# A change to a kernel

A Trainium2 kernel in Tile. Each change is traced through the code before it is run; then its result is given, and at the end why.

## The inputs

From the reference program:

~~~python
D_MODEL = 1024
BATCH = 1
SEQ = 256
DEPTH = 1
MLA_HEADS = 8
MLA_NOPE = 64
MLA_ROPE = 32
MLA_QK = MLA_NOPE + MLA_ROPE
MLA_V = 64
MLA_W = MLA_HEADS * MLA_V
MLA_Q_RANK = 256
MLA_KV_RANK = 128
ROPE_THETA = 10000.0
Q_BLOCK = 128
RWKV_HEADS = 8
RWKV_N = 64
RWKV_W = RWKV_HEADS * RWKV_N
DECAY_LORA = 64
AAA_LORA = 64
GATE_LORA = 128
MIX_W = MLA_W + RWKV_W
MLA_IN = MLA_Q_RANK + MLA_KV_RANK + MLA_ROPE
RWKV_IN = 3 * RWKV_W + DECAY_LORA + AAA_LORA + GATE_LORA
IN_W = MLA_IN + RWKV_IN
N_GROUPS = 4
EXPERTS_PER_GROUP = 8
N_EXPERTS = N_GROUPS * EXPERTS_PER_GROUP
TOP_K = 2
D_EXPERT = 256
NORM_EPS = 1e-6
LNX_EPS = 64e-5
DEPTH_2 = 2
D_PLE = 256
D_POOL = 512
D_CONV = D_MODEL - D_POOL
POOL_WINDOWS = (2, 4, 8, 16)
N_POOL_GROUPS = len(POOL_WINDOWS)
POOL_GROUP_DIM = D_POOL // N_POOL_GROUPS
CONV_WIDTH = 31
D_IN_PROJ = D_POOL + 2 * D_CONV
D_FF_DENSE = 2816
N_EXPERTS_2 = 8
D_FF_EXPERT = 3584
N_DENSE = (DEPTH_2 + 1) // 2
N_MOE = DEPTH_2 // 2
LN_EPS = 1e-5
def setup_inputs(seed=0):
    out = dict(first_inputs(seed))
    for name, value in second_inputs(seed + 1).items():
        if name != "x":
            out[name + "_2"] = value
    return out
def setup_inputs(seed=0):
    import zlib
    import numpy as np
    out = dict(_drawn_inputs(seed))
    spreads = {}
    factors = {'g_cq': 39.512,
     'rw_k_k': 44.671,
     'rw_k_a': 3.895,
     'rw_lnx_g': 7.944,
     'rw_lnx_b': 34.814,
     'b_group': 39.959,
     'b_expert': 22.173,
     'pool_scale_2': 5.848,
     'conv_b_2': 6.229,
     'conv_ln_g_2': 21.887,
     'conv_ln_b_2': 24.998,
     'g_kn': 16.512,
     'g_ckv': 3.293,
     'g_qn': 3.153,
     'g_mla_out': 6.902,
     'g_ffn': 4.526}
    for name, (base, spread) in spreads.items():
        noise = np.random.default_rng([zlib.crc32(name.encode()), seed]).standard_normal(out[name].shape)
        drawn = base * np.exp(spread * noise) if base else spread * noise
        out[name] = __import__('jax').numpy.asarray(drawn.astype(out[name].dtype))
    for name, factor in factors.items():
        out[name] = (out[name] * factor).astype(out[name].dtype)
    return out
~~~

## The kernel

This version passes the check below. Parts that the changes do not touch are left out, as marked.

~~~python
import math
from contextlib import ExitStack
import concourse.bass as bass
import concourse.tile as tile
from concourse import mybir
from concourse.masks import make_identity
F32 = mybir.dt.float32
F32R = mybir.dt.float32r
I32 = mybir.dt.int32
U32 = mybir.dt.uint32
AF = mybir.ActivationFunctionType
ALU = mybir.AluOpType
AX = mybir.AxisListType
PSUM = bass.MemoryType.PSUM
ADD, SUB, MUL = ALU.add, ALU.subtract, ALU.mult
MAX, MIN, EQ = ALU.max, ALU.min, ALU.is_equal
P = 128
D = 1024
KC = D // P
NT = 2
TOK = 256
# ... lines 22 to 27 left out
class Kern:
# ... lines 29 to 35 left out
    def psum(self, ctx, bufs=8, name="ps"):
        return ctx.enter_context(self.tc.tile_pool(name=name, bufs=bufs, space=PSUM))
    def ps(self, pool=None):
        return (pool or self.ps_pool).tile([P, 512], F32, tag="ps", name=self.nm("ps"))
# ... lines 40 to 49 left out
        self.one = self.c([P, 1])
        nc.vector.memset(self.one, 1.0)
        self.ident = self.c([P, P])
# ... lines 53 to 58 left out
    def stream_pools(self, ctx, raw=6, split=3, side="left"):
        tc = self.tc
        self.raw = ctx.enter_context(tc.tile_pool(name="raw", bufs=raw, reuse_waits="tile", side=side))
        self.spl = ctx.enter_context(tc.tile_pool(name="spl", bufs=split, reuse_waits="tile", side=side))
    def load(self, src, kc, n, room=None, queue=None, parts=1):
        r = self.t(self.raw, [P, kc, n], F32, tag="raw") if room is None else room.rearrange("p (k n) -> p k n", k=kc)
        for i in range(parts):
            o = (slice(None), slice(i * kc // parts, (i + 1) * kc // parts))
            self.loaded = (queue or self.nc.sync).dma_start(r[o], src.rearrange("(k p) n -> p k n", p=P)[o]).ins
        return r
    def split(self, src, shape=None, hi=None, lo=None, parts=1, engine=None):
        nc = self.nc
        if hi is None:
            shape = shape or list(src.shape)
            hi = self.t(self.spl, shape, F32R, tag="whi")
            lo = self.t(self.spl, shape, F32R, tag="wlo")
        parts = min(parts, src.shape[1]) if len(src.shape) > 2 else 1
        n = src.shape[1] // parts
        for i in range(parts):
            o = (slice(None), slice(i * n, (i + 1) * n))
            self.last = [nc.scalar.activation(hi[o], src[o], AF.Copy).ins,
                         (engine or nc.vector).tensor_tensor(lo[o], src[o], hi[o], op=SUB).ins]
        return hi, lo
    def behind(self, after):
        ctx = ExitStack()
        for i in after or ():
            ctx.enter_context(self.tc.issue_after(i))
        return ctx
    def mm3(self, out, a, b, first, last):
# ... lines 88 to 90 left out
        return mm(out, a[1], b[0], start=False, stop=last).ins
    def warm(self, func, after=None):
# ... lines 93 to 95 left out
    def columns(self, pool, items, tmp):
# ... lines 97 to 99 left out
        for name, ap in items:
            n = ap.shape[0]
            if rows + n > P:
                groups.append((group, rows))
                group, rows = [], 0
            group.append((name, ap, rows, n))
            rows += n
        groups.append((group, rows))
        for group, rows in groups:
            st = self.t(tmp, [P, P], F32, tag="colst", bufs=3)
# ... lines 110 to 112 left out
            nc.tensor.transpose(ps[:, :rows], st[:rows, :], self.ident[:rows, :rows])
# ... lines 114 to 118 left out
    def rstd(self, pool, ss, n, eps, shape=None):
# ... lines 120 to 123 left out
        self.root = nc.scalar.activation(v, v, AF.Sqrt).ins
        return v
    def transpose_rows(self, rows, hi, lo, col=None, bias=None, full=None):
        nc = self.nc
        for c in range(KC):
            ps = self.ps()
            for t in range(NT):
                nc.tensor.transpose(ps[:, t * P:(t + 1) * P], rows[t][:, c * P:(c + 1) * P], self.ident)
# ... lines 132 to 135 left out
            else:
                g = col[:, c:c + 1]
                nc.scalar.activation(hi[:, c, :], s, AF.Copy, scale=g)
                nc.vector.scalar_tensor_tensor(lo[:, c, :], s, g, hi[:, c, :], op0=MUL, op1=SUB)
def mixer1(K, a, x, late, beside):
    nc, tc = K.nc, K.tc
    with ExitStack() as ctx:
        def open_pool(name, bufs=1, side="left"):
# ... lines 144 to 147 left out
        tmp = open_pool("m1t", 2)[1]
# ... lines 149 to 152 left out
        K.ps_pool = K.psum(ctxA)
        T = lambda shape, dt=F32: K.t(pool, shape, dt)
        L = lambda shape, dt=F32: K.t(poolL, shape, dt)
        A = lambda shape, dt=F32: K.t(poolA, shape, dt)
        W = lambda shape, tag, dt=F32, bufs=None: K.t(tmp, shape, dt, tag=tag, bufs=bufs)
        WB = lambda shape, tag, dt=F32, bufs=None: K.t(tmpB, shape, dt, tag=tag, bufs=bufs)
        WC = lambda shape, tag, dt=F32, bufs=None: K.t(tmpC, shape, dt, tag=tag, bufs=bufs)
        WA = lambda shape, tag, dt=F32, bufs=None: K.t(tmpA, shape, dt, tag=tag, bufs=bufs)
        row = lambda ap: ap.rearrange("l (n p) -> (l n) p", p=P)
        cols = K.columns(pool, [("g_mix", row(a["g_mix"]))], tmp)
        K.warm(AF.Sqrt)
        w_in = lambda c0: K.load(a["w_in"][0, :, c0:c0 + 256], KC, 256)
        w_lat = lambda h: K.load(a["w_in"][0, h * 512:(h + 1) * 512, 0:416], 4, 416)
        early = [w_in(1952)]
        xr = []
        for t in range(NT):
# ... lines 169 to 171 left out
            rs = K.rstd(tmp, ss, D, 1e-6)
            xn = WA([P, D], "row")
            nc.vector.tensor_scalar(xn, x[:, t, :], rs, None, op0=MUL)
            xr.append(xn)
        hT = (A([P, KC, TOK], F32R), A([P, KC, TOK], F32R))
        K.transpose_rows(xr, hT[0], hT[1], col=cols["g_mix"])
# ... lines 178 to 183 left out
        ], tmp))
        omu = T([P, 14])
        nc.vector.tensor_scalar(omu, cols["mu"], -1.0, 1.0, op0=MUL, op1=ADD)
        oka = T([P, 4])
        nc.vector.tensor_scalar(oka, cols["k_a"], -1.0, 1.0, op0=MUL, op1=ADD)
        early += [w_lat(0), w_lat(1)]
        w2 = A([64, 512])
        nc.sync.dma_start(w2, a["rw_w2"][0])
        a2 = A([P, 512])
        nc.sync.dma_start(a2[64:128, :], a["rw_a2"][0])
        g2 = A([P, 512])
        nc.sync.dma_start(g2, a["rw_g2"][0])
        w0 = A([1, 512])
        nc.sync.dma_start(w0, a["rw_w0"])
        pos = T([P, NT], I32)
        nc.sync.dma_start(pos, a["positions"].rearrange("b (t p) -> p (b t)", p=P))
        g = nc.gpsimd
        cum = T([P, 260])
# ... lines 202 to 212 left out
        bo = T([P, P])
# ... lines 214 to 216 left out
        pick = T([P, P])
# ... lines 218 to 222 left out
        gmask = T([P, 128])
# ... lines 224 to 229 left out
        lmask = T([P, 7, P])
# ... lines 231 to 242 left out
        def feats(col0, width, each):
            for m in range(width // P):
                if m % 2 == 0:
                    w = K.split(early[0] if col0 == 1952 else w_in(col0 + m * P))
# ... lines 247 to 255 left out
        lora = A([P, 2, TOK])
# ... lines 257 to 259 left out
        halves = [K.split(early[1 + h]) for h in range(2)]
        gt, lat = L([P, 4, TOK]), L([P, NT, 416])
        lss = T([P, 2, NT])
# ... lines 263 to 272 left out
        sg = A([P, NT, 512])
        for t in range(NT):
# ... lines 275 to 277 left out
            nc.scalar.activation(sg[:, t, :], ps, AF.Sigmoid)
        ag = A([P, 4, TOK])
# ... lines 280 to 291 left out
        ei, ex, ev = A([P, 4, TOK]), A([P, 4, TOK]), A([P, 4, TOK])
        for c in range(4):
            ps = K.ps()
            for t in range(NT):
                l = sg[:, t, c * P:(c + 1) * P]
# ... lines 297 to 303 left out
        hsum = T([P, 32])
# ... lines 305 to 313 left out
        rr = A([P, 4, TOK])
# ... lines 315 to 318 left out
        kr, kk = A([P, 4, TOK]), A([P, 4, TOK])
# ... lines 320 to 324 left out
        def k_each(m, ps):
# ... lines 326 to 330 left out
            norms.append((m, sq))
# ... lines 332 to 346 left out
        rn = A([P, TOK])
# ... lines 348 to 378 left out
        K.ps_pool = K.psum(ctx, 4, "ps1")
# ... lines 380 to 414 left out
        for i, gcol in enumerate((cols["g_cq"][:, 0:1], cols["g_cq"][:, 1:2], cols["g_ckv"][:, 0:1])):
            ps = K.ps(ps_mla)
            for t in range(NT):
                nc.tensor.transpose(ps[:, t * P:(t + 1) * P], lat[:, t, i * P:(i + 1) * P], K.ident)
# ... lines 419 to 423 left out
        K.roots = []
        def heads(t):
            ts_ = slice(t * P, (t + 1) * P)
# ... lines 427 to 446 left out
            K.roots.append(K.root)
# ... lines 448 to 461 left out
            nc.vector.tensor_tensor(x1, q1, q2, op=SUB)
            nc.vector.tensor_tensor(x2, q3, q4, op=ADD)
            qT = WC([96, 8, P], "qT", bufs=1)
            for i, dst in enumerate((qT, kT[:, :, ts_])):
                for h in range(0, 8, 4):
                    ps = K.ps(ps_mla)
                    for hh in range(4):
                        nc.tensor.transpose(ps[:96, hh * P:(hh + 1) * P], qh[:, i, h + hh, :], K.ident)
                    nc.scalar.activation(dst[:, h:h + 4, :], ps[:96, :].rearrange("p (h t) -> p h t", h=4), AF.Copy)
            return qT
        def attend(t, qT):
# ... lines 473 to 476 left out
            for h4 in range(0, 8, 4):
# ... lines 478 to 493 left out
                for i in range(0, len(blocks), 4):
                    ps = K.ps(ps_mla)
                    for k, (h, b) in enumerate(blocks[i:i + 4]):
                        nc.tensor.transpose(ps[:, k * P:(k + 1) * P], s[:, h, b * P:(b + 1) * P], K.ident)
# ... lines 498 to 510 left out
            rs = K.rstd(tmp, ss, 512, 1e-6)
# ... lines 512 to 516 left out
        hf = lambda j: slice(64 * j, 64 * j + 64)
        HG, GR = [], []
        for t in range(NT):
            HG.append(K.t(poolB, [P, 8, P]))
            GR.append([K.t(poolB, [P, 8, 64]) for _ in range(2)])
# ... lines 522 to 535 left out
        id4 = K.ident.unsqueeze(1).to_broadcast([P, 4, P])
# ... lines 537 to 555 left out
        for t in range(NT):
            for j in range(2):
                ps = K.ps()
                for m in range(4):
                    nc.tensor.transpose(ps[:, m * P:(m + 1) * P], BK[:, m, t, 2 * j:2 * j + 2, :].rearrange("p j s -> p (j s)"),
                                        K.ident)
                o = K.t(poolB, [P, 512])
                nc.scalar.activation(o, ps, AF.Copy)
                BKr.append(o)
        for lev in range(1, 6):
            hl = {u: level(u, lev) for u in units}
            zs = {}
            for u in units:
                z = each4(hl[u], lambda h: xx[u][:, h, :])
                zs[u] = WB([P, 4, P], "TZ", bufs=4)
                with K.behind(K.roots[:1] if lev == 1 and u == units[0] else None):
# ... lines 572 to 583 left out
        for t in range(NT):
            ps = K.ps()
            for m in range(4):
                for j in range(2):
                    nc.tensor.matmul(ps[hf(1 - j), m * P:(m + 1) * P], X[:, m, t, 4 + j, :], K.ident, start=True, stop=True)
# ... lines 589 to 593 left out
            for m in range(4):
                nc.tensor.transpose(ps[:, m * P:(m + 1) * P], X[:, m, t, 2:4, :].rearrange("p j s -> p (j s)"), K.ident)
# ... lines 596 to 608 left out
        S = None
# ... lines 610 to 649 left out
            if c < 3:
                S = S2
                if c < 2:
                    Sg = WB([P, 4, 64], "Sg")
                    for m in range(4):
                        nc.scalar.activation(Sg[:, m, :], S[:, m, :], AF.Copy, scale=gam[:, m, c + 1:c + 2])
        bonus()
        ctxB.close()
        late_pool = lambda name, bufs: late.enter_context(tc.tile_pool(name=name, bufs=bufs, reuse_waits="tile", side="right"))
        poolD, tmpD = late_pool("m1D", 1), late_pool("m1Dt", 2)
# ... lines 660 to 665 stand in the diff
            bc = lambda z: z.unsqueeze(2).to_broadcast([P, 8, 64])
            m1 = WD([P, 8], "m1")
            nc.vector.tensor_reduce(m1, y, axis=AX.X, op=ADD)
            nc.vector.tensor_scalar(m1, m1, 1.0 / 64, None, op0=MUL)
            yc = WD([P, 8, 64], "TX")
            nc.vector.tensor_tensor(yc, y, bc(m1), op=SUB)
            sq = WD([P, 8, 64], "TY")
            nc.scalar.activation(sq, yc, AF.Square)
            m2 = WD([P, 8], "m2")
            nc.vector.tensor_reduce(m2, sq, axis=AX.X, op=ADD)
            rs = K.rstd(tmpD, m2, 64, 64e-5)
            nc.vector.tensor_tensor(yc, yc, bc(rs), op=MUL)
            yn.append(yc.rearrange("p h v -> p (h v)"))
        for m in range(4):
            ps = K.ps()
            for t in range(NT):
                nc.tensor.transpose(ps[:, t * P:(t + 1) * P], yn[t][:, m * P:(m + 1) * P], K.ident)
            o = WD([P, TOK], "fin")
            nc.scalar.activation(o, ps[:, :TOK], AF.Identity, scale=cols["lnx_g"][:, m:m + 1],
                                 bias=cols["lnx_b"][:, m:m + 1])
# ... lines 686 to 695 stand in the diff
            ps = K.ps(ps_mla)
            for t in range(NT):
                nc.tensor.transpose(ps[:, t * P:(t + 1) * P], out[:, t, m * P:(m + 1) * P], K.ident)
            gcol = cols["g_mla_out"][:, m:m + 1]
            nc.scalar.activation(cat[0][:, m, :], ps[:, :TOK], AF.Copy, scale=gcol)
            nc.vector.scalar_tensor_tensor(cat[1][:, m, :], ps[:, :TOK], gcol, cat[0][:, m, :], op0=MUL, op1=SUB)
    def finish():
        for nh in range(2):
            ps = [K.ps() for _ in range(NT)]
            for h in range(2):
                w = ahead[h] if nh == 0 else w_o(nh, h)
# ... lines 707 to 711 left out
            for t in range(NT):
                o = x[:, t, nh * 512:(nh + 1) * 512]
                nc.vector.tensor_tensor(o, ps[t], o, op=ADD)
    return finish
def iota_row(K, pool, n, base=0, dt=F32):
    nc = K.nc
    it = K.t(pool, [P, n], I32, tag=f"ioti{n}", bufs=1)
    nc.gpsimd.iota(it, pattern=[[1, n]], base=base, channel_multiplier=0)
# ... lines 720 to 722 left out
def top2(K, pool, vals, iota, A):
    nc = K.nc
    n = vals.shape[-1]
    W = lambda shape, tag, dt=F32: K.t(pool, shape, dt, tag=tag, bufs=2)
    m8, i8, f8, o1 = W([P, 8], "m8"), W([P, 8], "i8", U32), W([P, 8], "f8"), W([P, n], "o1")
    nc.vector.max(m8, vals)
    nc.vector.max_index(i8, m8, vals)
    nc.vector.tensor_copy(f8, i8)
    nc.vector.tensor_scalar(o1, iota[:, :n], f8[:, 0:1], None, op0=EQ)
    return m8, f8, nc.vector.scalar_tensor_tensor(A, iota[:, :n], f8[:, 1:2], o1, op0=EQ, op1=ADD).ins
def top2_weights(K, pool, m8, f8, iota, comb, scale=None):
    nc = K.nc
    n = comb.shape[-1]
    W = lambda shape, tag, dt=F32: K.t(pool, shape, dt, tag=tag, bufs=2)
    d, w1, w2, c1 = W([P, 1], "d"), W([P, 1], "w1"), W([P, 1], "w2"), W([P, n], "c1")
    nc.vector.tensor_tensor(d, m8[:, 1:2], m8[:, 0:1], op=SUB)
# ... lines 739 to 744 left out
    nc.vector.tensor_scalar(c1, iota[:, :n], f8[:, 0:1], w1, op0=EQ, op1=MUL)
    nc.vector.tensor_scalar(comb, iota[:, :n], f8[:, 1:2], w2, op0=EQ, op1=MUL)
    nc.vector.tensor_tensor(comb, comb, c1, op=ADD)
def moe1_small(K, a, pool):
    nc = K.nc
    T = lambda shape: K.t(pool, shape)
    E = 32
    wr = T([P, KC, 36])
    nc.scalar.dma_start(wr[:, :, 0:4], a["w_group"][0].rearrange("(p k) n -> p k n", k=KC))
    nc.scalar.dma_start(wr[:, :, 4:36], a["w_expert"][0].rearrange("(p k) n -> p k n", k=KC))
    br = T([P, 36])
    nc.scalar.dma_start(br[:, 0:4], a["b_group"].to_broadcast([P, 4]))
    nc.scalar.dma_start(br[:, 4:36], a["b_expert"].to_broadcast([P, E]))
    gp = T([P, KC])
    nc.scalar.dma_start(gp, a["g_ffn"].rearrange("l (p k) -> p (l k)", k=KC))
    return wr, br, gp
def moe1(K, a, x, wpool, small, beside=None, cap=32):
    nc, tc = K.nc, K.tc
    E, F = 32, 256
    with ExitStack() as ctx:
        def open_pool(name, bufs=1):
            return ctx.enter_context(tc.tile_pool(name=name, bufs=bufs, reuse_waits="tile", side="right"))
        pool, tmp, more = open_pool("e1"), open_pool("e1t", 2), open_pool("e1w", 2)
        T = lambda shape, dt=F32: K.t(pool, shape, dt)
        W = lambda shape, tag, dt=F32, bufs=None: K.t(tmp, shape, dt, tag=tag, bufs=bufs)
        wr, br, gp = small
        iota = iota_row(K, pool, 32)
        slots = iota
        if cap < 32:
            slots = T([P, 32])
            nc.gpsimd.tensor_copy(slots, iota)
            nc.gpsimd.memset(slots[:, cap:], -7.0)
        xn = (T([P, NT, D], F32R), T([P, NT, D], F32R))
        xp = K.t(more, [P, NT, D], tag="half", bufs=1)
        sq = T([P, NT, 2])
# ... lines 780 to 783 left out
        rs = T([P, NT])
        for t in range(NT):
            ss = W([P, 1], "ss")
            nc.vector.tensor_tensor(ss, sq[:, t, 0:1], sq[:, t, 1:2], op=ADD)
            nc.vector.tensor_copy(rs[:, t:t + 1], K.rstd(tmp, ss, D, 1e-6))
        tT = W([P, KC, TOK], "xg", bufs=1)
        for k in range(KC):
            ps = K.ps()
            for t in range(NT):
                nc.tensor.transpose(ps[:, t * P:(t + 1) * P], x[:, t, :].rearrange("q (p k) -> q k p", k=KC)[:, k, :], K.ident)
            if k % 2:
# ... lines 795 to 811 stand in the diff
        for t in range(NT):
            for o, i in ((0, 0), (8, 4)):
                n = 4 if i == 0 else E
                nc.vector.scalar_tensor_tensor(lt[:, t, o:o + n], lg[:, t * 36 + i:t * 36 + i + n], rs[:, t:t + 1], br[:, i:i + n],
                                               op0=MUL, op1=ADD)
        tops = []
        for t in range(NT):
            g8, gi, gf = W([P, 8], "g8"), W([P, 8], "gi", U32), W([P, 8], "gf")
            nc.vector.max(g8, lt[:, t, 0:8])
            nc.vector.max_index(gi, g8, lt[:, t, 0:8])
            nc.vector.tensor_copy(gf, gi)
            oh, ob = W([P, 4], "oh"), W([P, 4], "ob")
            nc.vector.tensor_scalar(oh, iota[:, 0:4], gf[:, 0:1], None, op0=EQ)
            nc.vector.tensor_scalar(ob, oh, -NEG, NEG, op0=MUL, op1=ADD)
            em = W([P, 4, 8], "em")
# ... lines 827 to 838 stand in the diff
        nc.vector.scalar_tensor_tensor(slot, ps[:, :2 * E].rearrange("p (t e) -> p t e", t=2), 1.0, A.bitcast(F32), op0=ADD, op1=MUL)
        nc.vector.tensor_scalar(slot, slot, -1.0, None, op0=ADD)
        def hots(e0):
            h = W([P, NT, 8, 32], "hot", F32R)
            for t in range(NT):
                eq = nc.vector.tensor_tensor(h[:, t], slots.unsqueeze(1).to_broadcast([P, 8, 32]),
                                             slot[:, t, e0:e0 + 8].unsqueeze(2).to_broadcast([P, 8, 32]), op=EQ).ins
            return h.rearrange("p t e s -> p t (e s)"), eq
        hotr, eq = hots(0)
        with K.behind([eq]):
            for t in range(NT):
                m8, f8, g8, gf = tops[t]
                nm, ex, gs = W([P, 1], "nm"), W([P, 4], "ex"), W([P, 1], "gs")
                nc.vector.tensor_scalar(nm, g8[:, 0:1], -1.0, None, op0=MUL)
                nc.scalar.activation(ex, lt[:, t, 0:4], AF.Exp, bias=nm, accum_out=gs)
                nc.vector.reciprocal(gs, gs)
                top2_weights(K, tmp, m8, f8, iota, comb[:, t, :], gs)
        for t in range(NT):
            nc.vector.scalar_tensor_tensor(over[:, t, :], slot[:, t, :], float(cap), comb[:, t, :], op0=ALU.is_ge, op1=MUL)
        ps = K.ps()
        for t in range(NT):
            nc.tensor.matmul(ps[:, :E], K.ones_r, A[:, t, :], start=(t == 0), stop=(t == 1))
        most, mosti = T([P, 1]), T([P, 1], I32)
        with K.behind([eq]):
            nc.vector.tensor_reduce(most, ps[:, :E], axis=AX.X, op=MAX)
        nc.vector.tensor_copy(mosti, most)
        def past():
            n = nc.values_load(mosti[0:1, 0:1], min_val=0, max_val=TOK)
            with tc.If(n > cap):
                tT = K.t(more, [P, 2, KC, F], F32, tag="gu")[:, 0]
                for k in range(KC):
                    ps = K.ps(K.ps_f)
                    for t in range(NT):
                        for i in range(2):
                            nc.tensor.matmul(ps[:, t * P:(t + 1) * P], xn[i].bitcast(F32)[:, t, k * P:(k + 1) * P], K.ident,
                                             start=(i == 0), stop=(i == 1))
                    nc.vector.tensor_scalar(tT[:, k, :], ps[:, :TOK], gp[:, k:k + 1], None, op0=MUL)
                w = K.t(more, [P, 2, KC, F], F32, tag="gu")
                v = K.t(more, [P, 2, D], tag="half", bufs=1)
                with tc.For_i(0, E, 1) as e:
# ... lines 879 to 882 left out
                    for t in range(NT):
                        ps = K.ps(K.ps_f)
                        for k in range(KC):
                            nc.tensor.matmul(ps, tT[:, k, t * P:(t + 1) * P], w[:, :, k, :], start=(k == 0), stop=(k == KC - 1))
                        sg, hid = W([P, F], "sg", bufs=1), W([P, F], "hid", bufs=1)
                        nc.scalar.activation(sg, ps[:, :F], AF.Silu)
                        nc.vector.tensor_tensor(hid.rearrange("q (k p) -> q p k", k=2), sg.rearrange("q (p k) -> q p k", k=2),
                                                ps[:, F:].rearrange("q (p k) -> q p k", k=2), op=MUL)
                        pt = K.ps(K.ps_f)
                        for k in range(2):
                            nc.tensor.transpose(pt[:, k * P:(k + 1) * P], hid[:, k * P:(k + 1) * P], K.ident)
# ... lines 894 to 906 left out
        for g in range(8):
            o = (g % 2) * P
            if g % 2 == 0:
# ... lines 910 to 913 left out
                for k in range(KC):
                    ps = K.ps()
                    n = 0
                    for z in xn:
# ... lines 918 to 920 left out
                            n += 1
                    if k % 2:
                        nc.scalar.activation(xg[:, k, :], ps[:, :256], AF.Copy, scale=gp[:, k:k + 1])
                    else:
                        nc.vector.tensor_scalar(xg[:, k, :], ps[:, :256], gp[:, k:k + 1], None, op0=MUL)
            for e in range(len(gu), min(4 * g + 4 + AHEAD[g], E)):
                w = K.t(more if e % 7 > 4 else wpool, [P, 2, KC, F], F32, tag="gu")
                parts = [w[:, 0], w[:, 1]]
                if e % 8 == 7 and e < 31:
                    parts[0] = K.t(more, [P, KC, F], F32, tag="half", bufs=1)
# ... lines 931 to 936 stand in the diff
                nc.sync.dma_start(w, a["w_down"][0, e].rearrange("(p k) d -> p k d", k=2))
                wd.append(w)
            if g == 7:
                past()
            ps = K.ps()
            for k in range(KC):
                for e in range(4):
                    for z, i in wg[e]:
                        to = ps[32 * e:32 * e + 32, i:i + F] if len(wg[e]) > 1 else ps[32 * e:32 * e + 32, :]
                        nc.tensor.matmul(to, xg[:, k, o + 32 * e:o + 32 * e + 32], z[:, k] if len(wg[e]) > 1 else z[:, :, k, :],
                                         start=(k == 0 and i == 0), stop=(k == KC - 1 and i == wg[e][-1][1]))
            sg = W([P, F], "sg", bufs=1)
            nc.scalar.activation(sg, ps[:, :F], AF.Silu)
            hid = W([P, F], "hid", bufs=1)
            nc.vector.tensor_tensor(hid.rearrange("q (k p) -> q p k", k=2), sg.rearrange("q (p k) -> q p k", k=2),
                                    ps[:, F:].rearrange("q (p k) -> q p k", k=2), op=MUL)
            pt = K.ps()
            for k in range(2):
                nc.tensor.transpose(pt[:, k * P:(k + 1) * P], hid[:, k * P:(k + 1) * P], K.ident)
# ... lines 956 to 958 left out
            for t in range(NT):
                nc.tensor.transpose(pt[:, t * P:(t + 1) * P], hotf[:, t, o:o + P], K.ident)
# ... lines 961 to 966 left out
            for e in range(4):
                r = slice(32 * e, 32 * e + 32)
                nc.vector.tensor_copy(cw[r], ps[r, e:e + 1])
            for h in range(2):
                dh = (W([P, 512], "dhi", F32R, 1), W([P, 512], "dlo", F32R, 1))
                ps = K.ps()
                hs = slice(h * 512, (h + 1) * 512)
# ... lines 974 to 978 left out
                nc.vector.scalar_tensor_tensor(dh[1], ps, cw, dh[0], op0=MUL, op1=SUB)
# ... lines 980 to 989 left out
PARTS = 4
# ... lines 991 to 996 left out
class Block2:
    def __init__(self, K, a, x):
        self.K, self.a, self.x = K, a, x
    def room(self, pool, xg_bufs):
        self.pool, self.xg_bufs = pool, xg_bufs
        self.pw = self.T([P, NT, D])
    def phase(self, name, f, *args):
        with self.K.tc.tile_pool(name=name, bufs=2, reuse_waits="tile") as self.tmp:
            f(*args)
    def T(self, shape, dt=F32):
        return self.K.t(self.pool, shape, dt)
    def W(self, shape, tag, dt=F32, bufs=None):
        return self.K.t(self.tmp, shape, dt, tag=tag, bufs=bufs)
    def pair(self, shape=(P, KC, TOK)):
        return tuple(self.K.t(self.pool, list(shape), F32R, tag=tag) for tag in ("xTh", "xTl"))
    def params(self, pool, brief, tmp):
        K, a = self.K, self.a
        row = lambda ap: ap.rearrange("l (n p) -> (l n) p", p=P)
        self.cols = K.columns(pool, [
            ("scale", row(a["pool_scale_2"])), ("cb", row(a["conv_b_2"])), ("lg", row(a["conv_ln_g_2"])),
            ("lb", row(a["conv_ln_b_2"]))] + [
            (f"w{l}", a["conv_w_2"][l, :, 0:P]) for l in range(2)], tmp)
        self.cw = K.columns(brief, [(f"w{l}", a["conv_w_2"][l].rearrange("j (c p) -> (j c) p", p=P)) for l in range(2)], tmp)
        self.taps = [K.t(pool, [P, NV, 8, 4]) for l in range(2)]
        self.id32 = K.t(pool, [P, 32])
    def fill_taps(self):
        K, nc = self.K, self.K.nc
        for l in range(2):
# ... lines 1025 to 1027 left out
            for g in range(4):
                i = slice(32 * g, 32 * g + 32)
                ps = K.ps()
                for r in range(4):
                    for m in range(NV):
                        n = 8 if r < 3 else 7
                        nc.tensor.matmul(ps[32 * r:32 * r + 32, 8 * m:8 * m + n], K.ident[i, i], w[i, CV + m, r:31:4],
# ... lines 1035 to 1038 left out
        for r in range(4):
            i = slice(32 * r, 32 * r + 32)
            nc.vector.tensor_copy(self.id32[i, :], K.ident[i, i])
    def pads(self):
        K, nc = self.K, self.K.nc
        self.rc = self.W([P, 4, TOK], "rc", bufs=1)
        cnt = iota_row(K, self.tmp, 16, base=1)
# ... lines 1046 to 1051 left out
    def rows_T(self, hl, tiles=range(NT)):
        K, nc = self.K, self.K.nc
        for t in tiles:
            for q in range(2):
                ps = K.ps()
                for c in range(4):
                    cc = 4 * q + c
                    nc.tensor.transpose(ps[:, c * P:(c + 1) * P], self.x[:, t, cc * P:(cc + 1) * P], K.ident)
                o = lambda z: z[:, 4 * q:4 * q + 4, t * P:(t + 1) * P]
                K.split(ps.rearrange("p (c t) -> p c t", c=4), hi=o(hl[0]), lo=o(hl[1]))
    def feat(self, hl, wh, m, ps):
        K = self.K
# ... lines 1064 to 1070 left out
    def quarter(self, src, q, h):
        return self.K.split(self.K.load(src[q * 512:(q + 1) * 512, h * 512:(h + 1) * 512], 4, 512), parts=PARTS)
    def rows_out(self, hl, src, acc, halves=(0, 1), ahead={}, hook=None, at=0, cols=(0, 1)):
        K = self.K
        after, ws = None, {}
        for q in halves:
            for n, (t, h) in enumerate(((0, 0), (0, 1), (1, 0), (1, 1)) if q or at else ((0, 0), (1, 0), (0, 1), (1, 1))):
                if h not in cols:
                    continue
                if (q, h) not in ws:
                    with K.behind(after):
                        ws[q, h] = ahead[q, h] if (q, h) in ahead else self.quarter(src, q, h)
                parts = len(acc[t]) - 1 if h else 1
                for p in range(parts):
                    i = slice(p * 512 // parts, (p + 1) * 512 // parts)
# ... lines 1086 to 1092 left out
    def norm(self, acc, gname, bname, l, tags=("lng", "lnb"), sizes=(D, D), bufs=1, after=None, gb=None):
        K, nc, a, x = self.K, self.K.nc, self.a, self.x
        gb = gb or [self.W([P, n], tag, bufs=bufs)[:, :D] for tag, n in zip(tags, sizes)]
        with K.behind(after):
            for z, n in zip(gb, (gname, bname)):
                (nc.sync if after else nc.scalar).dma_start(z, a[n][l:l + 1, :].to_broadcast([P, D]))
        for t in range(NT):
# ... lines 1100 to 1108 left out
            rs = K.rstd(self.tmp, mv[:, 1:2], 1, 1e-5)
            for h in range(2):
                i = slice(h * 512, (h + 1) * 512)
                nc.vector.scalar_tensor_tensor(x[:, t, i], x[:, t, i], mv[:, 0:1], gb[0][:, i], op0=SUB, op1=MUL)
                K.applied = [nc.vector.scalar_tensor_tensor(x[:, t, i], x[:, t, i], rs, gb[1][:, i], op0=MUL, op1=ADD).ins]
        yield NT
    def mixer(self, l):
        K, nc, a, x = self.K, self.K.nc, self.a, self.x
        col = lambda n, m: self.cols[n][:, 4 * l + m:4 * l + m + 1]
        win = a["w_in_2"][l]
        if l:
            wr = self.T([P, KC, 8])
            nc.sync.dma_start(wr, a["router_w_2"][0].rearrange("(k p) n -> p k n", p=P))
            self.wr = K.split(wr, hi=self.T([P, KC, 8], F32R), lo=self.T([P, KC, 8], F32R))
        blk = lambda c0, qs=(0, 1): [K.split(K.load(win[q * 512:(q + 1) * 512, c0:c0 + 512], 4, 512), parts=PARTS) for q in qs]
# ... lines 1124 to 1126 left out
        with K.behind(K.last):
# ... lines 1128 to 1130 left out
        with K.behind(first):
# ... lines 1132 to 1136 left out
        for m in range(4):
# ... lines 1138 to 1149 left out
            nc.gpsimd.tensor_tensor(d, d, u[:, 16:], op=SUB)
            ds.append(d)
# ... lines 1152 to 1157 left out
        with K.behind(first):
# ... lines 1159 to 1162 left out
        for m in ORD:
# ... lines 1164 to 1166 left out
            sg = self.W([P, TOK], "sgate", bufs=1)
            nc.scalar.activation(sg, pg[:, :TOK], AF.Sigmoid)
            vp = self.W([P, TOK + 30], "vpad", bufs=2) if m else self.W([P, TOK + 30], "vpad0", bufs=1)
            nc.gpsimd.memset(vp[:, 0:30], 0.0)
            nc.vector.tensor_tensor(vp[:, 30:], sg, pv[:, :TOK], op=MUL)
            if m == 0:
                v0 = vp
            if m >= CV:
# ... lines 1175 to 1185 left out
                v4.append(v)
# ... lines 1187 to 1190 left out
        for m in range(4):
# ... lines 1192 to 1194 left out
            nc.vector.scalar_tensor_tensor(cat[1][:, m, :], ps[:, :TOK], col("scale", m), cat[0][:, m, :], op0=MUL, op1=SUB)
        for m in range(NV):
# ... lines 1197 to 1203 left out
            if m == 0:
                dg.append(diagonals(3))
        ps = K.ps()
# ... lines 1207 to 1215 left out
        ps = K.ps()
        for m in range(4):
            nc.tensor.matmul(ps[:, :TOK], K.ones, sq[:, m, :], start=(m == 0), stop=(m == 3))
        rs = K.rstd(self.tmp, ps[:, :TOK], 512, 1e-5)
# ... lines 1220 to 1222 left out
        for m in range(4):
            nc.vector.tensor_tensor(y[:, m, :], y[:, m, :], rs, op=MUL)
            nc.scalar.activation(y[:, m, :], y[:, m, :], AF.Silu, scale=col("lg", m), bias=col("lb", m))
            K.split(y[:, m, :], hi=sp[0][:, m, :], lo=sp[1][:, m, :])
# ... lines 1227 to 1229 left out
        w = [K.split(K.load(a["conv_pw_2"][l], 4, 512), parts=PARTS)]
        cat = [self.W([P, 4 * TOK], tag, F32R, 1).rearrange("p (c t) -> p c t", c=4) for tag in ("cbth", "cbtl")]
        for m in range(4):
            ps = K.ps()
            self.feat(sp, w, m, ps[:, :TOK])
            K.split(ps[:, :TOK], hi=cat[0][:, m, :], lo=cat[1][:, m, :])
# ... lines 1236 to 1246 left out
    def ple_part(self, l):
        K = self.K
        w = K.load(self.a["ple_w_2"][l], 2, D)
        if l:
            self.ple_w = K.split(w, parts=PARTS, engine=K.nc.gpsimd)
# ... lines 1252 to 1254 left out
        for c in range(2):
            K.split(w[:, c, :], hi=hi[c], lo=lo[c])
        self.ple_w = (hi, lo)
    def ple_rows(self, l):
        K, nc, a = self.K, self.K.nc, self.a
# ... lines 1260 to 1264 left out
        for t in range(NT):
            ps = K.ps()
            for c in range(2):
                nc.tensor.transpose(ps[:, c * P:(c + 1) * P], pr[t][:, c * P:(c + 1) * P], K.ident)
            K.split(ps[:, :256].rearrange("p (c t) -> p c t", c=2), hi=pT[0][:, :, t * P:(t + 1) * P], lo=pT[1][:, :, t * P:(t + 1) * P])
        return pT
    def ple_products(self, t, pT):
        K, nc = self.K, self.K.nc
        of = lambda z, c, i: z[c][:, i] if isinstance(z, list) else z[:, c, i]
        for h in range(2):
            i = slice(h * 512, (h + 1) * 512)
# ... lines 1276 to 1279 left out
    def ple(self, l, out=None):
        K, nc, a, x = self.K, self.K.nc, self.a, self.x
        gate = a["ple_gate_w_2"][l]
        if l:
            xT = self.xT
            ahead = {(0, h): K.split(K.load(gate[0:512, h * 512:(h + 1) * 512], 4, 512), parts=PARTS, engine=nc.gpsimd) for h in range(2)}
            acc = [[K.ps() for _ in range(2 + t)] for t in range(NT)]
            self.rows_out(xT, gate, acc, ahead=ahead, hook=lambda: self.rows_T(xT, (1,)), at=1)
# ... lines 1288 to 1292 left out
        for t, c0, n in ((0, 0, 512), (0, 512, 512), (1, 0, 512)) + (((1, 512, 256), (1, 768, 256)) if l else ((1, 512, 512),)):
            g = self.W([P, 512], "pg")[:, :n]
            h, i = c0 // 512 + c0 // 256 % 2, slice(c0, c0 + n)
# ... lines 1296 to 1300 left out
    def dense(self):
        K, nc, a = self.K, self.K.nc, self.a
        xT, after = self.xT, self.after
# ... lines 1304 to 1306 left out
        for f in range(nf + 1):
            u, m = divmod(f, 2)
            if f < nf:
                if m == 0:
                    c0 = u * 256
                    w1 = [K.split(K.load(a["dense_w1_2"][0, :, c0:c0 + 256], KC, 256))]
                    w3 = [K.split(K.load(a["dense_w3_2"][0, :, c0:c0 + 256], KC, 256))]
# ... lines 1314 to 1316 left out
                sg, hd = self.W([P, TOK], "fsg"), self.W([P, TOK], "fhd")
                nc.scalar.activation(sg, ps[:, :TOK], AF.Silu)
                if f == nf - 1:
                    K.warm(AF.Sqrt, sg[:, 0:1])
                nc.vector.tensor_tensor(hd, sg, ps[:, TOK:], op=MUL)
                hh = K.split(hd, hi=self.W([P, TOK], "fhh", F32R), lo=self.W([P, TOK], "fhl", F32R))
            if todo is not None:
                f_, hh_ = todo
                if f_ % 2 == 0:
                    with K.behind(after if f_ == 0 else None):
                        w2 = K.split(K.load(a["dense_w2_2"][0, f_ * P:f_ * P + 256, :], 2, D))
# ... lines 1328 to 1334 left out
    def moe(self, cap=P):
        K, nc, tc, a, x = self.K, self.K.nc, self.K.tc, self.a, self.x
        E, NS, HALF = 8, 2, P // 2
        MS, R = 1792, 7
        BANKS = ((0, 512), (512, 512), (1024, 512), (1536, 256))
        iota = iota_row(K, self.pool, P)
# ... lines 1341 to 1346 left out
        ps = K.ps()
        for t in range(NT):
            n = 0
            for z in self.wr:
# ... lines 1351 to 1356 left out
        for t in range(NT):
            rows = [nc.scalar.activation(xs[0][:, t, :], x[:, t, :], AF.Copy).ins]
            nc.vector.tensor_tensor(xs[1][:, t, :], x[:, t, :], xs[0][:, t, :], op=SUB)
        lT = self.W([P, 512], "sg", bufs=1)[:E, :TOK]
        nc.vector.tensor_copy(lT, ps[:E, :TOK])
        lg = K.ps()
        for t in range(NT):
            nc.tensor.transpose(lg[:, t * E:(t + 1) * E], lT[:, t * P:(t + 1) * P], K.ident[:E, :E])
        lt = self.W([P, NT, E], "lt")
        nc.vector.tensor_copy(lt, lg[:, :NT * E].rearrange("p (t e) -> p t e", t=2))
        A, comb, slot = self.T([P, NT, E], F32R), self.T([P, NT, E]), self.T([P, NT, E])
        tops = [top2(K, self.tmp, lt[:, t, :], iota, A[:, t, :]) for t in range(NT)]
        ps = K.ps()
        nc.tensor.matmul(ps[:, :2 * E], K.upper_r, A.rearrange("p t e -> p (t e)"), start=True, stop=False)
        nc.tensor.matmul(ps[:, E:2 * E], K.ones_r, A[:, 0, :], start=False, stop=True)
        for t in range(NT):
            nc.tensor.matmul(ps[:, 2 * E:3 * E], K.ones_r, A[:, t, :], start=(t == 0), stop=(t == 1))
        nc.vector.scalar_tensor_tensor(slot, ps[:, :2 * E].rearrange("p (t e) -> p t e", t=2), 1.0, A.bitcast(F32), op0=ADD, op1=MUL)
        nc.vector.tensor_scalar(slot, slot, -1.0, None, op0=ADD)
        cnt, cnti = self.T([P, E]), self.T([P, E], I32)
        nc.scalar.activation(cnt, ps[:, 2 * E:3 * E], AF.Copy)
        slots = K.t(self.pool, [P, P], F32, tag=f"ioti{P}", bufs=1)
        nc.gpsimd.tensor_copy(slots.rearrange("p (s i) -> p i s", i=2), iota.rearrange("p (i s) -> p i s", i=2))
        twice = iota[:, :HALF].unsqueeze(1).to_broadcast([P, 2, HALF])
        def gather(e):
            h = self.W([P, NT, P], "hot", F32R)
            for t in range(NT):
                self.hot = [nc.vector.tensor_scalar(h[:, t, :], slots, slot[:, t, e:e + 1], None, op0=EQ).ins]
# ... lines 1385 to 1419 left out
        def up(few, e, g, to, k, w):
            for b, (o, n) in enumerate(BANKS):
                piece(few, g[:, k], w, slice(o, o + n), to[b][:, :n], k == 0, k == KC - 1, b < 2)
        def down(few, s, hd, acc, j, w):
            c0, c, cuts = j % 4 * MS, j % 4 * MS, 0
            while c < c0 + MS:
                c1 = min((c // 512 + 1) * 512, c0 + MS)
                r, h = divmod(c // 512, 2)
                i, to = slice(c - c0, c1 - c0), acc[h][:, c % 512:c % 512 + c1 - c]
# ... lines 1429 to 1432 left out
                else:
                    o = slice(h * HALF, h * HALF + HALF) if few else slice(0, P)
                    mm(to[o], hd[1][:, R + r, ::2 if few else 1], w[0][:, i], start=False, stop=False)
                c = c1
        def turn(few, rows, pt, c0):
            for c in range(c0, min(c0 + 4, 2 * R)):
                z = rows[:, c // R * (MS // 2) + c % R:(c // R + 1) * (MS // 2):R]
                o = pt[:, (c - c0) * P:(c - c0 + 1) * P]
                nc.tensor.transpose(o.rearrange("p (s i) -> p i s", i=2) if few else o, z, K.ident)
        def transposed(e, h):
            ps = K.ps()
            two = self.W([P, 512], "sg", bufs=1)[:, :TOK].rearrange("p (t q) -> p t q", t=NT)
            for t in range(NT):
                nc.vector.tensor_scalar(two[:, t, :].rearrange("p (i s) -> p i s", i=2), twice, slot[:, t, e:e + 1], None, op0=EQ)
            arms(e, lambda few: [nc.tensor.transpose(ps[:, t * P:(t + 1) * P], two[:, t, :] if few else
                                                     h[:, t, :].bitcast(F32), K.ident) for t in range(NT)])
# ... lines 1449 to 1458 left out
        def ended(acc, h, bufs=1):
            return K.split(acc[h], hi=self.W([P, 512], "dh", F32R, 1), lo=self.W([P, 512], "dl", F32R, 1))
# ... lines 1461 to 1468 left out
        def finish_last(e, acc, hotT):
            z = self.W([P, MS], "gs", F32R, 1)
            ds = [ended(acc, 0), K.split(acc[1], hi=z[:, :512], lo=z[:, 512:1024])]
# ... lines 1472 to 1475 left out
            for t in self.norm(None, "ln2_g_2", "ln2_b_2", 1, after=[K.loaded], gb=[gb[:, :D], gb[:, D:2 * D]]):
                if t == 1:
                    self.rows_T(self.xT, (0,))
                if t < NT:
                    with K.behind(K.applied if t else None):
                        for h in range(2):
                            add(e, ps[t][h], t, h)
        def past():
            ps = K.ps()
            n = nc.values_load(mosti[0:1, 0:1], min_val=0, max_val=TOK)
            with tc.If(n > cap):
# ... lines 1487 to 1490 left out
                sg = b0[:, 1536:]
                w = b1[:, :1024]
                hd, hT = b1[:, 1024:1536], self.W([P, 512], "sg", bufs=1)
# ... lines 1494 to 1501 left out
                for r0 in range(cap, TOK, P):
# ... lines 1503 to 1505 left out
                    with tc.For_i(0, E, 1) as e:
# ... lines 1507 to 1509 left out
                        with tc.If(ne_ > r0):
                            for t in range(NT):
                                nc.vector.tensor_scalar(h2[:, t, :], iota, sl[:, t, 0:1], None, op0=EQ)
# ... lines 1513 to 1520 left out
                            for t in range(NT):
                                nc.tensor.transpose(ps[:, t * P:(t + 1) * P], h2[:, t, :], K.ident)
                            nc.vector.tensor_copy(hotT, ps[:, :TOK].rearrange("p (t q) -> p t q", t=2))
                            pick = lambda n_: a[n_][0, bass.ds(e, 1)].rearrange("e k f -> (e k) f")
                            for s in range(7):
                                i = slice(s * 512, (s + 1) * 512)
                                half(pick("exp_w1_2")[:, i])
                                nc.scalar.activation(sg, ps, AF.Silu)
# ... lines 1529 to 1567 left out
        def ahead(n):
# ... lines 1569 to 1593 left out
        def turned(i, c, pts):
# ... lines 1595 to 1603 left out
            sg = self.W([P, 512], "sg", bufs=1)
# ... lines 1605 to 1667 left out
def whole(tc, a, out):
    nc = tc.nc
    with ExitStack() as ctx:
        K = Kern(nc, tc, ctx)
# ... lines 1672 to 1679 left out
        with ExitStack() as late:
            small = []
            def beside(tmp):
                B.params(b2c, m1c, tmp)
                small.extend(moe1_small(K, a, m1c))
# ... lines 1685 to 1693 left out
        K.ps_pool = K.psum(ctx, name="ps4")
# ... lines 1695 to 1732 left out
~~~

## The check

Each version is built for the chip and then run in the instruction-level simulator with its race detector on. The run must end, and the outputs must be finite and agree with the reference within bounds. A version can fail by a data race, a semaphore race, a deadlock, NaN or inf, wrong values, a read of memory that it has not written, or a refusal by the build. The simulator fills memory that was never written with NaN and refuses most reads of bytes that still belong to an earlier tile. Tile gives a tile its slot at its first write; tiles of one tag take their slots in the order in which the code first writes them, while other ready work may be reordered; a deadlock over slots is found when the kernel is built.

## Change 1, to the kernel above

~~~diff
--- before.py
+++ after.py
@@ -660,6 +660,10 @@
         K.stream_pools(late, 3, 2, "right")
         WD = lambda shape, tag, dt=F32, bufs=None: K.t(tmpD, shape, dt, tag=tag, bufs=bufs)
         cat = (K.t(poolD, [P, KC, TOK], F32R), K.t(poolD, [P, KC, TOK], F32R))
+        w_o = lambda nh, h, engine=None: K.split(
+            K.load(a["w_o"][0, h * 512:(h + 1) * 512, nh * 512:(nh + 1) * 512], 4, 512, queue=nc.gpsimd if nh and h else None),
+            engine=engine)
+        ahead = [w_o(0, h) for h in range(2)]
         yn = []
         for t in range(NT):
             y = yrow[t]
@@ -686,10 +690,6 @@
             nc.vector.tensor_tensor(o, o, bon[:, m, :], op=ADD)
             nc.vector.tensor_tensor(o, o, gt[:, m, :], op=MUL)
             K.split(o, hi=cat[0][:, 4 + m, :], lo=cat[1][:, 4 + m, :])
-        w_o = lambda nh, h, engine=None: K.split(
-            K.load(a["w_o"][0, h * 512:(h + 1) * 512, nh * 512:(nh + 1) * 512], 4, 512, queue=nc.gpsimd if nh and h else None),
-            engine=engine)
-        ahead = [w_o(0, h) for h in range(2)]
         attend(1, qT1)
         beside(tmp)
         for m in range(4):
@@ -795,17 +795,18 @@
                 nc.scalar.activation(tT[:, k, :], ps[:, :TOK], AF.Copy, scale=gp[:, k:k + 1])
             else:
                 nc.vector.tensor_scalar(tT[:, k, :], ps[:, :TOK], gp[:, k:k + 1], None, op0=MUL)
+        both = T([P, 36])
+        nc.gpsimd.tensor_tensor(both, K.ident[:, :36], K.ident[:, 64:100], op=ADD)
         ps = K.ps()
         for k in range(KC):
-            nc.tensor.matmul(ps[:36, :TOK], wr[:, k, :], tT[:, k, :], start=(k == 0), stop=(k == KC - 1))
-        lT = W([P, TOK], "sg", bufs=1)[:36, :]
-        nc.vector.tensor_copy(lT, ps[:36, :TOK])
+            nc.tensor.matmul(ps[64 * (k % 2):64 * (k % 2) + 36, :TOK], wr[:, k, :], tT[:, k, :], start=(k < 2), stop=(k >= KC - 2))
+        lT = W([P, TOK], "sg", bufs=1)
+        nc.gpsimd.memset(lT[32:64], 0.0)
+        nc.vector.tensor_copy(lT[:36], ps[:36, :TOK])
+        nc.scalar.activation(lT[64:100], ps[64:100, :TOK], AF.Copy)
         lg = K.ps()
         for t in range(NT):
-            turn = nc.tensor.transpose(lg[:, t * 36:(t + 1) * 36], lT[:, t * P:(t + 1) * P], K.ident[:36, :36]).ins
-        if beside:
-            with K.behind([turn]):
-                beside()
+            nc.tensor.matmul(lg[:, t * 36:(t + 1) * 36], lT[:100, t * P:(t + 1) * P], both[:100], start=True, stop=True)
         lt = T([P, NT, 40])
         nc.gpsimd.memset(lt, NEG)
         A, comb, slot, over = T([P, NT, E], F32R), T([P, NT, E]), T([P, NT, E]), T([P, NT, E])
@@ -827,12 +828,14 @@
             nc.vector.tensor_tensor(em, lt[:, t, 8:40].rearrange("p (g e) -> p g e", g=4),
                                     oh.unsqueeze(2).to_broadcast([P, 4, 8]), op=MUL)
             nc.vector.tensor_tensor(em, em, ob.unsqueeze(2).to_broadcast([P, 4, 8]), op=ADD)
-            tops.append(top2(K, tmp, em.rearrange("p g e -> p (g e)"), iota, A[:, t, :])[:2] + (g8, gf))
+            *top, chosen = top2(K, tmp, em.rearrange("p g e -> p (g e)"), iota, A[:, t, :])
+            tops.append((*top, g8, gf))
         for t in range(NT):
             nc.scalar.activation(xp[:, t, :].rearrange("q (k p) -> q p k", k=KC),
                                  x[:, t, :].rearrange("q (p k) -> q p k", k=KC), AF.Copy, scale=rs[:, t:t + 1])
             nc.scalar.activation(xn[0][:, t, :], xp[:, t, :], AF.Copy)
-            nc.gpsimd.tensor_tensor(xn[1][:, t, :], xp[:, t, :], xn[0][:, t, :], op=SUB)
+            with K.behind([chosen]):
+                nc.vector.tensor_tensor(xn[1][:, t, :], xp[:, t, :], xn[0][:, t, :], op=SUB)
         ps = K.ps()
         nc.tensor.matmul(ps[:, :2 * E], K.upper_r, A.rearrange("p t e -> p (t e)"), start=True, stop=False)
         nc.tensor.matmul(ps[:, E:2 * E], K.ones_r, A[:, 0, :], start=False, stop=True)
@@ -931,6 +934,8 @@
                 for z, n in zip(parts, ("w_gate", "w_up")):
                     nc.sync.dma_start(z, a[n][0, e].rearrange("(p k) f -> p k f", k=KC))
                 gu.append([(w, 0)] if e % 8 < 7 or e == 31 else [(z, i * F) for i, z in enumerate(parts)])
+            if g == 1 and beside:
+                beside()
             wg, wd = gu[4 * g:], []
             for e in range(4 * g, 4 * g + 4):
                 w = K.t(wpool, [P, 2, D], F32, tag=("dn1", "dn0")[e % 4 // 2], bufs=2)
~~~

### Trace

1. The hunks in order.
 - Mixer, first hunk: `w_o` and `ahead = [w_o(0, h) for h in range(2)]` move above the `yn` loop. Pools `raw` (3) and `spl` (2) are touched.
 - Mixer, second hunk: the old definition is removed.
 - Router hunk: a new tile `both` [128,36]. The logits are split over `ps[0:36]` and `ps[64:100]`. `lT` uses 100 rows, the two transposes become matmuls, and `turn` and the early `beside()` go.
 - Choice hunk: `chosen` is unpacked from `top2`. The residual subtraction moves from GpSimd to VectorE behind `chosen`.
 - Expert hunk: `beside()` is called at `g == 1`.

2. Does the moved `w_o` use a name or a pool that does not exist yet? `K.stream_pools(late, 3, 2, "right")` is the line just above and sets `K.raw` and `K.spl`. The body reads `a`, `K` and `nc` only. `ahead` takes raw slots 0 and 1 and both `whi` and `wlo` slots. Between it and `finish`, the printed splits are `K.split(o, hi=cat[0]..., lo=cat[1]...)`, which pass their own destinations and take no slot. The third request is in `finish` with `nh` = 1, after `w = ahead[h] if nh == 0` has been read. The order over slots is therefore the old one.

3. Could the earlier split wait on something that comes after it? The right-hand space was freed by `ctxB.close()`, and every reader of those tiles was traced before that line. The DMA waits only on earlier work, the ACT copy waits on the DMA, and the VectorE subtraction waits on the DMA and the ACT copy. `attend(1, qT1)` comes later and holds nothing they need. No cycle arises from the printed lines.

4. Router accumulation, by trips.
 - k=0: output partitions 0–35, `start` true.
 - k=1: output partitions 64–99, `start` true.
 - k=2: partitions 0–35, `start` false.
 - k=5: partitions 64–99, `start` false, `stop` false.
 - k=6 and k=7: `stop` true, one for each half.

 Does the `start` at k=1 wipe the partial of k=0 in the same bank? The Trainium skill's PSUM page gives the zero region as the bank times the quadrants written. M=36 rounds up to 64, so k=0 clears partitions 0–63 and k=1 clears 64–127. The groups share no quadrant, and each half sums four of the eight chunks.

5. Is the output at partition 64 a legal tile? The start is one of 0/32/64/96, and 36 columns fit in the 64 remaining. Both halves use all 128 rows, so they are different column tiles on the same row tile, for which the page permits one bank. The expert product in the same function writes `ps[32 * e:32 * e + 32, ...]` with operands of the same row extent.

6. Who writes the 100 rows of `lT` that the next matmul reads? `nc.gpsimd.memset(lT[32:64], 0.0)` gives rows 32–63. `nc.vector.tensor_copy(lT[:36], ps[:36, :TOK])` then gives 0–35. `nc.scalar.activation(lT[64:100], ...)` gives 64–99. Rows 32–35 are written twice, memset first in code order. Tile tracks the write-after-write and orders GpSimd before VectorE. The union is 0–99 with no gap, so no NaN remains to be multiplied by zero. Rows 100–127 are excluded by `lT[:100]` and `both[:100]`.

7. Do VectorE and ScalarE collide in the bank when they evacuate it? They read quadrants 0–1 and 2–3, and Tile serializes any same-bank pair of two engines. Each output starts at the partition where its input starts: 0 and 64. GpSimd touches SBUF only.

8. Is the fold right? `both[p, j]` is ident[p, j] + ident[p, 64+j], which is one at p=j and at p=64+j, for j in 0..35. The product with `lT[:100, t * P:(t + 1) * P]` as stationary operand yields [128, 36], with element (q, j) equal to lT[j, q] + lT[64+j, q]. That is the sum of even and odd chunks. Rows 36–63 meet zeros on both sides. The output columns are 0–35 and 36–71, which the reader indexes as `lg[:, t * 36 + i:...]`. The second `start=True` clears the first's bits, but the first is finished and its data stays.

 The sum order differs from before, which moves the last bits of a logit. A near tie in the group pick or in the top-2 within that rounding is the exposure, and it is small.

9. Does the `sg` tag hold two live tiles? It has one slot of [P, TOK] F32. The later `sg` is [P, F] with F=256, the same size, and is first written in the expert loop, after `lT` has been read. `both` adds 144 bytes per partition before padding. The total cannot be formed from the printed lines.

10. `*top, chosen = top2(...)`: `top2` returns m8, f8 and an `.ins`. `(*top, g8, gf)` therefore has four members, as `m8, f8, g8, gf = tops[t]` expects. `chosen` after the loop is the VectorE instruction of t=1.

 Can `K.behind([chosen])` close a cycle? The subtraction waits for `chosen`, whose inputs run from `lt`, `lg`, `ps` and `tT` back to `x` and `rs`. None of them reads `xn`. The VectorE operands `xp` and `xn[0]` both start at partition 0, and the F32/F32R mix is the form that `split` uses on VectorE. Nothing later in the queue is needed by an earlier instruction.

11. What waited on the removed `beside()`? The edge from `turn` only delayed it. The caller's argument lies in left-out lines, so which function it is, and with that what it allocates, is not seen. If it is `fill_taps`, it reads `cw` in `m1c`, the pool that also holds `small`. `gp` from `small` is still read in later groups' gathers, so that pool outlives g=1. It is called once, at g=1, before that group's `wd` loads. The call opens with the gate and up tiles already requested in order, and its PSUM tiles are requested between those of other groups. Any name `turn` needed later in `moe1` does not appear in the printed lines.

12. Weighing: no printed line gives a fault. The riskiest new access is the read of `lT[:100]`, whose middle rows no matmul result fills. It is closed by `nc.gpsimd.memset(lT[32:64], 0.0)` ahead of the copies. Second is the split accumulation, closed by quadrant-wise zero regions. The residual doubts are the unseen argument for `beside`, the unseen space total and a near-tied route. The forecast is that the version should pass.

Verdict before the run: it passes the check (chance of passing: 82 in 100).

### Result

The version passed the check.

## Why change 1 passed

A near version failed with a data race:

~~~text
PsumBankConflict: PSUM bank conflict (core 0): PE WRITE(ps_482_2385) and the earlier PE WRITE(ps_482_2385) both use PSUM bank 4, partitions 0-31, and nothing orders them: the earlier instruction is PE instruction #1080 and engine PE is only synchronized with PE instructions through #1079. PSUM collision: two Tensor Engine matmuls from different row tiles (stationary operands at SBUF partitions 0 and 64, tiling mode 64x128) write the same PSUM bank quadrant (partitions 0-127 and 0-127) without ordering. The PE array runs different row tiles of one tiling mode concurrently; on trn2 this is NRT error 1004 (PSUM_COLLISION) at 4 or more fp32 columns per matmul and silently wrong sums at 1-2 colum [cut]
~~~

From that version to this one:

~~~diff
--- before.py
+++ after.py
@@ -796,14 +796,16 @@
             else:
                 nc.vector.tensor_scalar(tT[:, k, :], ps[:, :TOK], gp[:, k:k + 1], None, op0=MUL)
+        both = T([P, 36])
+        nc.gpsimd.tensor_tensor(both, K.ident[:, :36], K.ident[:, 64:100], op=ADD)
         ps = K.ps()
         for k in range(KC):
             nc.tensor.matmul(ps[64 * (k % 2):64 * (k % 2) + 36, :TOK], wr[:, k, :], tT[:, k, :], start=(k < 2), stop=(k >= KC - 2))
         lT = W([P, TOK], "sg", bufs=1)
+        nc.gpsimd.memset(lT[32:64], 0.0)
         nc.vector.tensor_copy(lT[:36], ps[:36, :TOK])
         nc.scalar.activation(lT[64:100], ps[64:100, :TOK], AF.Copy)
         lg = K.ps()
         for t in range(NT):
-            for r in (slice(0, 36), slice(64, 100)):
-                nc.tensor.matmul(lg[:, t * 36:(t + 1) * 36], lT[r, t * P:(t + 1) * P], K.ident[r, r], start=(r.start == 0), stop=(r.start == 64))
+            nc.tensor.matmul(lg[:, t * 36:(t + 1) * 36], lT[:100, t * P:(t + 1) * P], both[:100], start=True, stop=True)
         lt = T([P, NT, 40])
         nc.gpsimd.memset(lt, NEG)
~~~

The place most likely to break is the folding of the two partial logits, held at partitions 0–35 and 64–99 of `lT`, into one row of `lg`.

The near version folded them inside PSUM. For each `r in (slice(0, 36), slice(64, 100))` it issued a matmul into the same `lg[:, t * 36:(t + 1) * 36]`, with `lT[r, ...]` stationary. The operands start at partitions 0 and 64, so these are two row tiles writing one bank. The message says exactly this: "stationary operands at SBUF partitions 0 and 64, tiling mode 64x128", with nothing ordering the second PE write. The rule stands in the message and on the Trainium skill's PSUM page: different row tiles may not access one bank at the same time, and software must order them.

Here `nc.tensor.matmul(lg[...], lT[:100, ...], both[:100], start=True, stop=True)` contracts all 100 partitions in one matmul per `t`, so both writes come from the same row position. `both` supplies the addition. `nc.gpsimd.memset(lT[32:64], 0.0)` is the price: rows 36–63 now enter the contraction and need a written value.

The earlier split of `ps` at partitions 0 and 64 uses full-height operands, so it makes column tiles in disjoint quadrants, which that page permits.

On a chip. No chip run of this version is shown, and a pass in the simulator leaves that open.

The trace in hindsight. The forecast was right. Steps 6 and 8 decide it: rows 0–99 are all written, and `both` adds the halves in one matmul. Step 5 names the row-tile and column-tile distinction, but only for `ps`; the trace never states that the `lg` matmul's single row position is what avoids a collision. Step 2 is wrong in one detail: `K.stream_pools(late, 3, 2, "right")` is not "the line just above" `w_o`, since `WD` and `cat` stand between them; this changes nothing. Step 3 says "every reader of those tiles was traced before that line"; the pools that `ctxB` holds and some of their readers are in left-out lines, so the code shown does not establish it, though the pass does not contradict it. Step 11 rested on the unseen argument for `beside` and guessed `fill_taps`. The pass settles the doubts about `beside()`, space and near-tied routes for the check's inputs; other inputs are not run.

To carry over. When a contraction is split over partition ranges, check the start partition of each matmul's stationary operand: different row tiles of one tiling mode must not write the same PSUM bank quadrant unordered. If the ranges are merged into one contraction, check that the gap rows are written.
